# Hybrid attention and retention layers, a gated mixer, then routed experts

A Trainium2 kernel in Tile, and a series of changes to it. Each change is traced through the code, then its result is given.

Two layers run a feed-forward part and a mixer with retention heads and differential-attention heads over 272 positions; a second mixer block and a mixture of experts follow. The two layers' weight products split each fp32 operand into a high and a low part, and `mm3` adds three matmuls of those parts in PSUM. TensorE writes PSUM banks handed out by tag, ScalarE and VectorE read them into SBUF, GpSimd does SBUF elementwise work, and `load_w` brings weights by DMA from the sync queue. The generator `modulation` is stepped from `ffn` through `background`. Tile derives waits from the accesses to tiles, and a tile that needs a taken slot waits for the last access of the slot's former tile.

## The inputs

The reference program's inputs, by name, type and shape:

~~~text
x: float32 [1, 256, 1024]
meta_tokens: float32 [16, 1024]
ffn1_norm: float32 [2, 1024]
ffn1_w_gate: float32 [2, 1024, 2816]
ffn1_w_up: float32 [2, 1024, 2816]
ffn1_w_down: float32 [2, 2816, 1024]
mix_norm: float32 [2, 1024]
w_in: float32 [2, 1024, 3584]
ret_gn_w: float32 [2, 512]
diff_subln_w: float32 [2, 128]
diff_lambda_q1: float32 [2, 64]
diff_lambda_k1: float32 [2, 64]
diff_lambda_q2: float32 [2, 64]
diff_lambda_k2: float32 [2, 64]
w_out: float32 [2, 1024, 1024]
ffn2_norm: float32 [2, 1024]
ffn2_w_gate: float32 [2, 1024, 2816]
ffn2_w_up: float32 [2, 1024, 2816]
ffn2_w_down: float32 [2, 2816, 1024]
final_norm: float32 [1024]
c_2: float32 [1, 1024]
ctx_2: float32 [1, 256, 1024]
c_ctx_2: float32 [1024]
w_mod_2: float32 [1, 1024, 6144]
b_mod_2: float32 [1, 6144]
norm1_w_2: float32 [1, 1024]
w_in_2: float32 [1, 1024, 2560]
w_s_2: float32 [1, 4, 128, 128]
b_s_2: float32 [1, 4, 128]
q_norm_w_2: float32 [1, 64]
k_norm_w_2: float32 [1, 64]
hgrn_lb_logits_2: float32 [1, 2, 256]
hgrn_norm_w_2: float32 [1, 64]
w_out_2: float32 [1, 1024, 1024]
norm2_w_2: float32 [1, 1024]
w_grp_2: float32 [1, 1024, 4]
b_grp_2: float32 [1, 4]
w_exp_2: float32 [1, 1024, 32]
b_exp_2: float32 [1, 32]
w1_2: float32 [1, 32, 1024, 512]
w3_2: float32 [1, 32, 1024, 512]
w2_2: float32 [1, 32, 512, 1024]
~~~

## The kernel

This version passes the check below. Parts that the changes do not touch are left out, as marked.

~~~python
import math
from contextlib import ExitStack
import numpy as np
import concourse.bass as bass
import concourse.tile as tile
from concourse import mybir
F32 = mybir.dt.float32
F32R = mybir.dt.float32r
I32 = mybir.dt.int32
AF = mybir.ActivationFunctionType
ALU = mybir.AluOpType
AX = mybir.AxisListType
PSUM = bass.MemoryType.PSUM
P = 128
D = 1024
KC = D // P
SEQ = 256
NMETA = 16
T = SEQ + NMETA
DEPTH = 2
DFF = 2816
FC = DFF // P
DIN = 3584
EPS = 1e-6
HEADS = 4
TILES = ((16, 128), (144, 128), (0, 16))
def _rotation_tables():
    f = np.float32
    pos = np.arange(T, dtype=f)
    d = P
    angle = f(10000.0) ** (-np.linspace(0.0, 1.0, d // 2, dtype=f))
    fr = (pos[:, None] * angle[None, :]).astype(f)
    cos_r = np.repeat(np.cos(fr), 2, axis=1).T
    sin_r = np.repeat(np.sin(fr), 2, axis=1).T
    r = 16
    inv = f(500000.0) ** (-np.arange(0, r, 2, dtype=f) / f(r))
    fd = (pos[:, None] * inv[None, :]).astype(f)
    emb = np.concatenate([fd, fd], axis=1)
    cos_d = np.ones((64, T), f)
    sin_d = np.zeros((64, T), f)
    cos_d[:r] = np.cos(emb).T
    sin_d[:r] = np.sin(emb).T
    cos_d = np.concatenate([cos_d, cos_d])
    sin_d = np.concatenate([sin_d, sin_d])
    return np.concatenate([cos_r, sin_r, cos_d, sin_d], axis=1).astype(f)
def _rotation_matrices():
    pr = np.zeros((P, P), np.float32)
    for i in range(0, P, 2):
        pr[i + 1, i] = -1.0
        pr[i, i + 1] = 1.0
    pd = np.zeros((P, P), np.float32)
    for m in (0, 64):
        for i in range(8):
            pd[m + i + 8, m + i] = -1.0
            pd[m + i, m + i + 8] = 1.0
    return np.concatenate([pr, pd], axis=1)
def _decay():
    f = np.float32
    lg = np.log(f(1.0) - f(2.0) ** (f(-5.0) - np.arange(HEADS, dtype=f))).astype(f)
    rel = np.arange(T, dtype=f)[None, :] - np.arange(P, dtype=f)[:, None]
    out = np.zeros((P, HEADS, T), f)
    scale = f(P ** -0.5)
    for h in range(HEADS):
        out[:, h] = np.where(rel >= 0, np.exp(lg[h] * np.maximum(rel, 0)), 0).astype(f) * scale
    return out.reshape(P, HEADS * T)
def _tri():
    i = np.arange(P)
    return np.where(i[None, :] <= i[:, None], 0.0, -1e30).astype(np.float32)
def _sum_matrices():
    u = np.arange(P)[:, None]
# ... lines 71 to 81 left out
    out += [u <= t, u > t, u >= t, u < t, np.ones((P, P), bool)]
    return np.concatenate(out, axis=1).astype(np.float32)
def _level_masks():
    s_ = np.arange(P)[:, None]
    t = np.arange(P)[None, :]
    out = []
    for lv in range(LEVELS):
        bs = 2 << lv
        out.append((s_ // bs == t // bs) & (s_ // (bs // 2) != t // (bs // 2)))
    return np.concatenate(out, axis=1).astype(np.int32)
def _axial_tables():
    f = np.float32
    row = np.repeat(np.arange(4), 64).astype(f)
    col = np.tile(np.arange(64), 4).astype(f)
    inv = (f(1.0) / (f(10000.0) ** (np.arange(0, 32, 2, dtype=f) / f(32)))).astype(f)
    ang = np.stack([row[:, None] * inv, col[:, None] * inv], axis=1)
    cos, sin = np.cos(ang), np.sin(ang)
    c = np.stack([cos, cos], axis=2).reshape(SEQ, 64)
    s_ = np.stack([-sin, sin], axis=2).reshape(SEQ, 64)
    both = np.stack([c, s_]).reshape(2, 2, P, 64).transpose(2, 0, 1, 3)
    return np.ascontiguousarray(both.reshape(P, 256)).astype(f)
def _router_constants():
    iota = np.broadcast_to(np.arange(64, dtype=np.float32), (P, 64))
    rev = np.broadcast_to(np.concatenate([np.arange(4, 0, -1), np.arange(32, 0, -1)]).astype(np.float32), (P, 36))
    before = (np.arange(P)[:, None] < np.arange(P)[None, :]).astype(np.float32)
    return np.concatenate([iota, rev, before], axis=1)
LEVELS = 7
NPAIR = 16
CAP = 64
MOE_BUFS = 7
CONSTS = [
# ... lines 113 to 117 left out
    ("rot", _rotation_matrices),
    ("decay", _decay),
    ("tri", _tri),
    ("ident", lambda: np.eye(P, dtype=np.float32)),
]
PF = {}
def _pf_layout():
    o = 0
    for name, n in (("f1n0", 8), ("f1n1", 8), ("mxn0", 8), ("mxn1", 8), ("f2n0", 8), ("f2n1", 8),
                    ("fin", 8), ("n1w", 8), ("gn0", 4), ("gn1", 4), ("sub0", 1), ("sub1", 1),
                    ("c", 8), ("cctx", 8), ("hgw", 1)):
        PF[name] = (o, n)
        o += n
    return o
PF_N = _pf_layout()
class Kernel:
    def __init__(self, ctx, tc, A):
        self.ctx = ctx
        self.tc = tc
        self.nc = tc.nc
        self.A = A
    def pool(self, name, bufs=1, space=None, stack=None):
        kw = {} if space is None else {"space": space}
        return (stack or self.ctx).enter_context(self.tc.tile_pool(name=name, bufs=bufs, **kw))
    def setup(self):
        nc = self.nc
        cp = self.cp = self.pool("consts")
        self.pf = cp.tile([P, PF_N], F32, name="pf")
        nc.scalar.dma_start(self.pf, self.A["pf"])
        self.ident = cp.tile([P, P], F32, name="ident")
        nc.scalar.dma_start(self.ident, self.A["ident"])
        self.ones = cp.tile([P, P], F32, name="ones")
        nc.gpsimd.memset(self.ones, 1.0)
        self.inv_d = cp.tile([P, 1], F32, name="inv_d")
        nc.gpsimd.memset(self.inv_d, 1.0 / D)
        self.mhalf = cp.tile([P, 32], F32, name="mhalf")
        nc.gpsimd.memset(self.mhalf, -0.5)
        self.eps_col = cp.tile([P, 1], F32, name="eps_col")
        nc.gpsimd.memset(self.eps_col, EPS)
        self.blk64 = cp.tile([P, P], F32, name="blk64")
# ... lines 158 to 164 left out
        self.hT = pp.tile([P, KC, T], F32, name="hT", tag="hT")
        self.g2row = pp.tile([P, D], F32, name="g2row")
    def pfc(self, name, k=0):
        o, _ = PF[name]
        return self.pf[:, o + k:o + k + 1]
    def rsqrt(self, out, ms):
        n = ms.free_size() if hasattr(ms, "free_size") else int(np.prod(ms.shape[1:]))
        e = self.mhalf[:ms.shape[0], :n]
        self.nc.gpsimd.tensor_tensor(out, ms, e, op=ALU.pow)
    def load_w(self, src, n, cols=256):
        raw = self.wp.tile([P, n, cols], F32, name="raw", tag="raw", bufs=3)
        self.nc.sync.dma_start(raw, src)
        return raw
    def split_w(self, raw, c, n):
        nc = self.nc
        part = raw[:, :, c * P:(c + 1) * P]
        hi = self.wp.tile([P, n, P], F32R, name="whi", tag="whi", bufs=4)
        nc.scalar.activation(hi, part, AF.Copy)
        lo = self.wp.tile([P, n, P], F32R, name="wlo", tag="wlo", bufs=4)
        nc.vector.tensor_tensor(lo, part, hi.bitcast(F32), op=ALU.subtract)
        return hi, lo
    def mm3(self, out, wh, wl, xh, xl, first, last):
        nc = self.nc
        nc.tensor.matmul(out, wh, xh, start=first, stop=False)
        nc.tensor.matmul(out, wh, xl, start=False, stop=False)
        nc.tensor.matmul(out, wl, xh, start=False, stop=last)
    def norm_in(self, gname, lo, need=True):
        nc, T0 = self.nc, lo
        self.xh = self.st.tile([P, KC, T], F32R, name="xh", tag="xh")
        self.xl = self.st.tile([P, KC, T], F32R, name="xl", tag="xl")
        acc = self.sm.tile([P, T], F32, name="acc", tag="acc", bufs=1)
        for k in range(KC):
# ... lines 197 to 202 left out
            else:
                sq = self.sm.tile([P, T], F32, name="sq", tag="sq", bufs=2)
                nc.scalar.activation(sq[:, T0:], h, AF.Square)
                nc.gpsimd.tensor_tensor(acc[:, T0:], acc[:, T0:], sq[:, T0:], op=ALU.add)
        tiles = [(c, o, n) for c, (o, n) in enumerate(TILES) if o >= T0]
        ps = self.aux("nrm")
        for c, o, n in tiles:
            nc.tensor.matmul(ps[:n, c:c + 1], acc[:, o:o + n], self.inv_d, start=True, stop=True)
        ms = self.sm.tile([P, 3], F32, name="ms", tag="ms", bufs=2)
        rs = self.sm.tile([P, 3], F32, name="rs", tag="rs", bufs=2)
# ... lines 213 to 217 left out
        self.rs = rs
        ps2 = self.aux("rb")
        for c, o, n in tiles:
            dg = self.sm.tile([P, P], F32, name="dg", tag="dg", bufs=2)
            nc.vector.tensor_scalar(dg[:n, :n], self.ident[:n, :n], rs[:n, c:c + 1], None, op0=ALU.mult)
            nc.tensor.matmul(ps2[:, o:o + n], self.ones[:n, :], dg[:n, :n], start=True, stop=True)
        rb = self.sm.tile([P, T], F32, name="rb", tag="rb", bufs=2)
        nc.scalar.activation(rb[:, T0:], ps2[:, T0:T], AF.Copy)
        self.rb = rb
    def mm(self, name):
        return self.ps.tile([P, 512], F32, name=name, tag="mm", bufs=4)
    def aux(self, name):
        return self.ps.tile([P, 512], F32, name=name, tag="aux", bufs=2)
    def ffn(self, l, nm, T0):
        nc, N = self.nc, T - T0
        A = self.A
        wg = A[nm + "_w_gate"][l].rearrange("(k p) f -> p k f", p=P)
        wu = A[nm + "_w_up"][l].rearrange("(k p) f -> p k f", p=P)
        wd = A[nm + "_w_down"][l].rearrange("(k p) f -> p k f", p=P)
        ah = self.st.tile([P, FC, T], F32R, name="ah", tag="A")
        al = self.st.tile([P, FC, T], F32R, name="al", tag="B")
        xh, xl, rb = self.xh, self.xl, self.rb
        for f2 in range(FC // 2):
            s = slice(f2 * 256, f2 * 256 + 256)
            rg = self.load_w(wg[:, :, s], KC)
            ru = self.load_w(wu[:, :, s], KC)
            for c in range(2):
                f = 2 * f2 + c
                pp = []
                for raw in (rg, ru):
                    wh, wl = self.split_w(raw, c, KC)
                    ps = self.mm("pgu")
                    for k in range(KC):
                        self.mm3(ps[:, :N], wh[:, k], wl[:, k], xh[:, k, T0:], xl[:, k, T0:],
                                 k == 0, k == KC - 1)
                    pp.append(ps)
                g = self.sm.tile([P, T], F32, name="g", tag="g", bufs=2)
                nc.vector.tensor_tensor(g[:, :N], pp[0][:, :N], rb[:, T0:], op=ALU.mult)
                nc.scalar.activation(g[:, :N], g[:, :N], AF.Silu)
                u = self.sm.tile([P, T], F32, name="u", tag="u", bufs=2)
                nc.vector.tensor_tensor(u[:, :N], pp[1][:, :N], rb[:, T0:], op=ALU.mult)
                nc.gpsimd.tensor_tensor(u[:, :N], u[:, :N], g[:, :N], op=ALU.mult)
                nc.scalar.activation(ah[:, f, :N], u[:, :N], AF.Copy)
                nc.vector.tensor_tensor(al[:, f, :N], u[:, :N], ah[:, f, :N].bitcast(F32), op=ALU.subtract)
            self.background()
        for d2 in range(KC // 2):
            pp = [self.mm("pd"), self.mm("pd")]
            for k0, n in ((0, 8), (8, 8), (16, 6)):
                raw = self.load_w(wd[:, k0:k0 + n, d2 * 256:d2 * 256 + 256], n)
                for c in range(2):
                    wh, wl = self.split_w(raw, c, n)
                    for k in range(n):
                        kk = k0 + k
                        self.mm3(pp[c][:, :N], wh[:, k], wl[:, k], ah[:, kk, :N], al[:, kk, :N],
                                 kk == 0, kk == FC - 1)
            for c in range(2):
                d = 2 * d2 + c
                nc.vector.scalar_tensor_tensor(self.hT[:, d, T0:], pp[c][:, :N], 0.5, self.hT[:, d, T0:],
                                               op0=ALU.mult, op1=ALU.add)
            self.background()
    def background(self):
        next(self.mod, None)
    def mix(self, l, T0):
# ... lines 281 to 283 left out
        mixA = self.st.tile([P, FC, T], F32, name="mixA", tag="A")
        yhl = self.st.tile([P, FC, T], F32R, name="yhl", tag="B")
        vt = self.pp.tile([P, 2, 3, 512], F32, name="vt", tag="vt")
        tb = self.st.tile([P, 4, T], F32, name="tb", tag="tb")
        lam = self.lam[l]
        for i in range(4):
            nc.gpsimd.tensor_tensor(tb[:, i], self.tab[:, i], rb, op=ALU.mult)
        gs = mixA[:, 16:20]
        itiles = [x for x in enumerate(TILES) if x[1][0] >= T0]
        def project(col0, n, use):
            for c2 in range(n // 2):
                raw = self.load_w(w_in[:, :, col0 + c2 * 256:col0 + c2 * 256 + 256], KC)
                for c in range(2):
                    wh, wl = self.split_w(raw, c, KC)
                    ps = self.mm("pj")
                    for k in range(KC):
                        self.mm3(ps[:, :T], wh[:, k], wl[:, k], xh[:, k], xl[:, k], k == 0, k == KC - 1)
                    use(2 * c2 + c, ps)
        def use_gate(h, ps):
            g = self.sm.tile([P, T], F32, name="g", tag="g", bufs=2)
            nc.vector.tensor_tensor(g, ps[:, :T], rb, op=ALU.mult)
            nc.scalar.activation(g, g, AF.Silu)
            nc.gpsimd.tensor_scalar(gs[:, h], g, self.pfc("gn%d" % l, h), None, op0=ALU.mult)
        def use_rot(base, kind):
            def use(h, ps):
                qs = self.sm.tile([P, T], F32, name="u", tag="u", bufs=2)
                nc.scalar.activation(qs, ps[:, :T], AF.Copy)
                pr = self.aux("rot")
                nc.tensor.matmul(pr[:, :T], self.rot[:, kind * P:(kind + 1) * P], qs, start=True, stop=True)
                t1 = self.sm.tile([P, T], F32, name="sq", tag="sq", bufs=2)
                nc.gpsimd.tensor_tensor(t1, qs, tb[:, 2 * kind], op=ALU.mult)
                t2 = self.sm.tile([P, T], F32, name="g", tag="g", bufs=2)
                nc.vector.tensor_tensor(t2, pr[:, :T], tb[:, 2 * kind + 1], op=ALU.mult)
                nc.vector.tensor_tensor(mixA[:, base + h], t1, t2, op=ALU.add)
            return use
        def use_v(kind):
            def use(h, ps):
                qs = self.sm.tile([P, T], F32, name="u", tag="u", bufs=2)
                nc.scalar.activation(qs, ps[:, :T], AF.Copy)
                pt = self.aux("vtp")
                for c, (o, n) in enumerate(TILES):
                    nc.tensor.transpose(pt[:n, c * P:(c + 1) * P], qs[:, o:o + n], self.ident)
                for c, (o, n) in enumerate(TILES):
                    nc.scalar.activation(vt[:n, kind, c, h * P:(h + 1) * P], pt[:n, c * P:(c + 1) * P],
                                         AF.Copy, scale=rs[:n, c:c + 1])
            return use
        def diff_head(h):
            q = mixA[:, h]
            k = mixA[:, 4 + h]
            for c, (o, n) in itiles:
                nk = o + n
                ps = self.ps.tile([P, 2, 512], F32, name="sc", tag="sc", bufs=1)
                for m in range(2):
                    r = slice(64 * m, 64 * m + 64)
                    nc.tensor.matmul(ps[:n, m, :nk], q[r, o:o + n], k[r, :nk], start=True, stop=True)
                dg = ps[:n, :, o:o + n]
                nc.vector.tensor_tensor(dg, dg, self.tri[:n, None, :n].to_broadcast([n, 2, n]), op=ALU.add)
                mx = self.sm.tile([P, 4], F32, name="mx", tag="mx", bufs=3)
                nc.vector.tensor_reduce(mx[:n, 0:2], ps[:n, :, :nk], axis=AX.X, op=ALU.max)
                nc.vector.tensor_scalar(mx[:n, 2:4], mx[:n, 0:2], -0.125, None, op0=ALU.mult)
                pr = self.sm.tile([P, 2, T], F32, name="pr", tag="pr", bufs=2)
                sm = self.sm.tile([P, 4], F32, name="ssum", tag="ssum", bufs=3)
                for m in range(2):
                    nc.scalar.activation(pr[:n, m, :nk], ps[:n, m, :nk], AF.Exp, bias=mx[:n, 2 + m:3 + m],
                                         scale=0.125, accum_out=sm[:n, m:m + 1])
                nc.vector.reciprocal(sm[:n, 2:4], sm[:n, 0:2])
                nc.vector.tensor_scalar(pr[:n, 1, :nk], pr[:n, 1, :nk], sm[:n, 3:4], lam[:n],
                                        op0=ALU.mult, op1=ALU.mult)
                nc.vector.scalar_tensor_tensor(pr[:n, 0, :nk], pr[:n, 0, :nk], sm[:n, 2:3], pr[:n, 1, :nk],
                                               op0=ALU.mult, op1=ALU.subtract)
                js = [(jc, jo, jn) for jc, (jo, jn) in enumerate(TILES) if jo <= o]
                pt = self.aux("atp")
                aT = self.sm.tile([P, 3 * P], F32, name="aT", tag="aT", bufs=2)
                for jc, jo, jn in js:
                    nc.tensor.transpose(pt[:jn, jc * P:jc * P + n], pr[:n, 0, jo:jo + jn], self.ident[:n, :n])
                if c == 1:
                    nc.scalar.activation(aT[:, 0:256], pt[:, 0:256], AF.Copy)
# ... lines 361 to 363 left out
                po = self.mm("po")
                for i, (jc, jo, jn) in enumerate(js):
                    nc.tensor.matmul(po[:n, :P], aT[:jn, jc * P:jc * P + n], vt[:jn, 1, jc, h * P:(h + 1) * P],
                                     start=i == 0, stop=i == len(js) - 1)
                st2 = self.sm.tile([P, 4], F32, name="st2", tag="st2", bufs=2)
                junk = self.sm.tile([P, P], F32, name="junk", tag="dg", bufs=2)
                nc.scalar.activation(junk[:n], po[:n, :P], AF.Square, accum_out=st2[:n, 0:1])
                nc.vector.tensor_scalar(st2[:n, 1:2], st2[:n, 0:1], 1.0 / P, EPS, op0=ALU.mult, op1=ALU.add)
                self.rsqrt(st2[:n, 2:3], st2[:n, 1:2])
                on = self.sm.tile([P, P], F32, name="on", tag="on", bufs=2)
                nc.vector.tensor_scalar(on[:n], po[:n, :P], st2[:n, 2:3], 1.0 - self.lambda_init[l],
                                        op0=ALU.mult, op1=ALU.mult)
                pt = self.aux("otp")
                nc.tensor.transpose(pt[:, :n], on[:n], self.ident[:n, :n])
                sw = self.pfc("sub%d" % l)
# ... lines 379 to 382 left out
        SOFF = {2: 0, 0: 272, 1: 528}
        def ret_head(h):
            q = mixA[:, 8 + h]
            k = mixA[:, 12 + h]
            sT = self.sm.tile([P, 656], F32, name="sT", tag="sT", bufs=2)
            for c, (o, n) in enumerate(TILES):
                i0 = max(o, T0)
                w = T - i0
                f0 = SOFF[c] + i0 - o
                ps = self.mm("rsc")
                nc.tensor.matmul(ps[:n, :w], k[:, o:o + n], q[:, i0:], start=True, stop=True)
                nc.vector.tensor_tensor(sT[:n, f0:f0 + w], ps[:n, :w],
                                        self.decay[:n, h * T + i0 - o:h * T + i0 - o + w], op=ALU.mult)
            for c, (o, n) in itiles:
                js = [(jc, jo, jn) for jc, (jo, jn) in enumerate(TILES) if jo <= o]
                po = self.mm("ro")
                for i, (jc, jo, jn) in enumerate(js):
                    f0 = SOFF[jc] + o - jo
                    nc.tensor.matmul(po[:n, :P], sT[:jn, f0:f0 + n], vt[:jn, 0, jc, h * P:(h + 1) * P],
                                     start=i == 0, stop=i == len(js) - 1)
                bs = self.sm.tile([P, 12], F32, name="bs", tag="bs", bufs=2)
                nc.vector.bn_stats(bs[:n, 0:6], po[:n, :P])
                nc.vector.bn_aggr(bs[:n, 6:8], bs[:n, 0:6])
                nc.vector.tensor_scalar(bs[:n, 8:9], bs[:n, 7:8], EPS, None, op0=ALU.add)
                self.rsqrt(bs[:n, 9:10], bs[:n, 8:9])
                on = self.sm.tile([P, P], F32, name="on", tag="on", bufs=2)
                nc.vector.tensor_scalar(on[:n], po[:n, :P], bs[:n, 6:7], bs[:n, 9:10],
                                        op0=ALU.subtract, op1=ALU.mult)
                pt = self.aux("rtp")
                nc.tensor.transpose(pt[:, :n], on[:n], self.ident[:n, :n])
                y = self.sm.tile([P, P], F32, name="y", tag="dg", bufs=2)
# ... lines 414 to 430 left out
        for d2 in range(KC // 2):
            raw = self.load_w(w_out[:, :, d2 * 256:d2 * 256 + 256], KC)
            for c in range(2):
                wh, wl = self.split_w(raw, c, KC)
                ps = self.mm("pw")
                for i, k in enumerate(order):
                    self.mm3(ps[:, T0:T], wh[:, k], wl[:, k], yhl[:, k, T0:], yhl[:, 8 + k, T0:],
# ... lines 438 to 440 left out
    def block1(self, stop=None, skip=False):
        nc, A = self.nc, self.A
        with ExitStack() as s:
            self.gp = self.pool("gp", stack=s)
            self.st = self.pool("st", stack=s)
            self.sm = self.pool("sm", stack=s)
            self.ps = self.pool("ps", space=PSUM, stack=s)
# ... lines 448 to 455 left out
            self.tab = self.st.tile([P, 4, T], F32, name="tab")
            nc.scalar.dma_start(self.tab, A["tab"].rearrange("p (i t) -> p i t", i=4))
            self.rot = self.st.tile([P, 2 * P], F32, name="rot")
            nc.scalar.dma_start(self.rot, A["rot"])
            self.tri = self.st.tile([P, P], F32, name="tri")
            nc.scalar.dma_start(self.tri, A["tri"])
            self.decay = self.st.tile([P, HEADS * T], F32, name="decay")
            nc.scalar.dma_start(self.decay, A["decay"])
            lq = self.st.tile([P, DEPTH, 4, 64], F32, name="lq")
# ... lines 465 to 467 left out
            for l in range(DEPTH):
                lt = self.st.tile([P, 6], F32, name="lam%d" % l)
                pr = self.sm.tile([P, 2, 64], F32, name="lpr", tag="dg", bufs=2)
                nc.vector.tensor_tensor(pr, lq[:, l, 0:2], lq[:, l, 2:4], op=ALU.mult)
                nc.vector.tensor_reduce(lt[:, 0:2], pr, axis=AX.X, op=ALU.add)
                nc.scalar.activation(lt[:, 2:4], lt[:, 0:2], AF.Exp)
                nc.vector.tensor_tensor(lt[:, 4:5], lt[:, 2:3], lt[:, 3:4], op=ALU.subtract)
                nc.vector.tensor_scalar(lt[:, 5:6], lt[:, 4:5], self.lambda_init[l], None, op0=ALU.add)
                self.lam.append(lt[:, 5:6])
            for l in range(DEPTH):
                T0 = NMETA if l == DEPTH - 1 else 0
                self.norm_in("f1n%d" % l, 0)
                self.ffn(l, "ffn1", 0)
# ... lines 481 to 492 left out
    def dump(self):
        self.nc.sync.dma_start(self.A["dump"].rearrange("(k p) t -> p k t", p=P), self.hT)
    def modulation(self):
        nc, A = self.nc, self.A
        w_mod = A["w_mod_2"]
        sc = self.cp.tile([P, 16], F32, name="silu_c")
        o = PF["c"][0]
        nc.scalar.activation(sc, self.pf[:, o:o + 16], AF.Silu)
        self.mcol = self.cp.tile([P, 4, KC], F32, name="mcol")
        self.mrow = self.dp.tile([4, 1, D], F32, name="mrow")
        for part in range(6):
            both = part < 2
            accs = []
            for i in range(2 if both else 1):
                acc = self.gp.tile([P, D], F32, name="macc", tag="macc%d" % i, bufs=1)
# ... lines 508 to 510 left out
            for k in range(KC):
                raw = self.gp.tile([P, D], F32, name="mraw", tag="mraw", bufs=2)
# ... lines 513 to 517 left out
            if both:
                for i, acc in enumerate(accs):
                    ps = self.aux("mc")
                    for k in range(KC):
                        nc.tensor.matmul(ps[:, k:k + 1], acc[:, k * P:(k + 1) * P], self.ones[:, 0:1],
                                         start=True, stop=True)
                    nc.vector.tensor_copy(self.mcol[:, 2 * i + part], ps[:, :KC])
            else:
                row = self.gp.tile([1, D], F32, name="mrow_sb", tag="macc1", bufs=1)
                for h in range(2):
                    ps = self.aux("mr")
                    nc.tensor.matmul(ps, self.ones, accs[0][:, h * 512:(h + 1) * 512], start=True, stop=True)
                    nc.scalar.activation(row[:, h * 512:(h + 1) * 512], ps[0:1, :], AF.Copy)
                nc.gpsimd.dma_start(self.mrow[part - 2], row)
            yield
    def split_k(self, raw, kh):
        nc = self.nc
        part = raw[:, 4 * kh:4 * kh + 4, :]
        hi = self.wp.tile([P, 4, 256], F32R, name="whi", tag="whi", bufs=4)
        nc.scalar.activation(hi, part, AF.Copy)
        lo = self.wp.tile([P, 4, 256], F32R, name="wlo", tag="wlo", bufs=4)
        nc.vector.tensor_tensor(lo, part, hi.bitcast(F32), op=ALU.subtract)
        return hi, lo
# ... lines 541 to 553 left out
    def bank(self, name):
        return self.ps.tile([P, 512], F32, name=name, tag="bk", bufs=6)
    def row_rstd(self, acc, name):
        nc = self.nc
        ps = self.bank("nrm")
        for c in range(2):
            nc.tensor.matmul(ps[:, c:c + 1], acc[:, c * P:(c + 1) * P], self.inv_d, start=True, stop=True)
        ms = self.sm.tile([P, 4], F32, name="ms", tag="ms", bufs=2)
        nc.vector.tensor_scalar(ms[:, 0:2], ps[:, 0:2], EPS, None, op0=ALU.add)
        self.rsqrt(ms[:, 2:4], ms[:, 0:2])
        ps2 = self.bank("rb")
        for c in range(2):
            dg = self.sm.tile([P, P], F32, name="dg", tag="dg", bufs=2)
            nc.vector.tensor_scalar(dg, self.ident, ms[:, 2 + c:3 + c], None, op0=ALU.mult)
            nc.tensor.matmul(ps2[:, c * P:(c + 1) * P], self.ones, dg, start=True, stop=True)
        rb = self.sm.tile([P, SEQ], F32, name="rb", tag="rb", bufs=2)
        nc.scalar.activation(rb, ps2[:, :SEQ], AF.Copy)
        return rb
    def sum_squares(self, src, name):
        nc = self.nc
        acc = self.sm.tile([P, SEQ], F32, name="acc", tag="acc", bufs=2)
        for k in range(KC):
            if k == 0:
                nc.scalar.activation(acc, src(k), AF.Square)
            else:
                sq = self.sm.tile([P, SEQ], F32, name="sq", tag="sq", bufs=2)
                nc.scalar.activation(sq, src(k), AF.Square)
                nc.gpsimd.tensor_tensor(acc, acc, sq, op=ALU.add)
        return acc
    def modulate(self, src, sc, sh, hi, lo, rb):
        nc = self.nc
        for k in range(KC):
            t = self.sm.tile([P, SEQ], F32, name="mt", tag="mt", bufs=2)
            nc.vector.scalar_tensor_tensor(t, src(k), sc[:, k:k + 1], rb, op0=ALU.mult, op1=ALU.mult)
            nc.scalar.activation(hi[:, k], t, AF.Identity, bias=sh[:, k:k + 1])
            nc.vector.scalar_tensor_tensor(lo[:, k], t, sh[:, k:k + 1], hi[:, k].bitcast(F32),
                                           op0=ALU.add, op1=ALU.subtract)
    def w2_block(self, col0):
        w = self.A["w_in_2"][0].rearrange("(k p) f -> p k f", p=P)
        return self.load_w(w[:, :, col0:col0 + 256], KC)
    def gate(self, z, name):
        nc = self.nc
        a = self.sm.tile([P, 2, 256], F32, name="ga", tag="t2", bufs=10)
# ... lines 597 to 599 left out
        lf = self.sm.tile([P, 2, 256], F32, name="glf", tag="t2", bufs=10)
        nc.vector.scalar_tensor_tensor(lf, z, 0.0, a, op0=ALU.min, op1=ALU.subtract)
        hi = self.xp.tile([P, 2, 256], F32R, name="lfh" + name, tag="lfh" + name[1])
        nc.scalar.activation(hi, lf, AF.Copy)
        lo = self.xp.tile([P, 2, 256], F32R, name="lfl" + name, tag="lfl" + name[1])
        nc.vector.tensor_tensor(lo, lf, hi.bitcast(F32), op=ALU.subtract)
        k = self.xp.tile([P, 2, 256], F32, name="k" + name, tag="gk" + name[1])
# ... lines 607 to 609 left out
    def head_rstd(self, src, n, bufs=2):
        nc = self.nc
        sq = self.sm.tile([P, 2, n * 64], F32, name="hsq", tag="t2", bufs=10)
        nc.scalar.activation(sq, src, AF.Square)
        ss = self.sm.tile([P, 2, 2 * n], F32, name="hss", tag="hss", bufs=2)
        nc.vector.tensor_reduce(ss[:, :, :n], sq.rearrange("p a (h d) -> p a h d", d=64), axis=AX.X, op=ALU.add)
        nc.vector.tensor_scalar(ss[:, :, :n], ss[:, :, :n], 1.0 / 64, EPS, op0=ALU.mult, op1=ALU.add)
        nc.gpsimd.tensor_tensor(ss[:, :, n:], ss[:, :, :n],
                                self.mhalf[:, :2 * n].rearrange("p (a n) -> p a n", a=2), op=ALU.pow)
        return ss[:, :, n:]
    def normed_heads(self, src, n):
        nc = self.nc
        rs = self.head_rstd(src, n)
        qn = self.sm.tile([P, 2, n * 64], F32, name="qn", tag="t2", bufs=10)
        for tt in range(2):
            nc.vector.tensor_tensor(qn[:, tt].rearrange("p (h d) -> p h d", d=64),
                                    src[:, tt].rearrange("p (h d) -> p h d", d=64),
                                    rs[:, tt, :, None].to_broadcast([P, n, 64]), op=ALU.mult)
        return qn
    def rope(self, qn, n, tab):
        nc = self.nc
        t1 = self.sm.tile([P, 2, n * 64], F32, name="rt1", tag="t2", bufs=10)
        t2 = self.sm.tile([P, 2, n * 64], F32, name="rt2", tag="t2", bufs=10)
        for tt in range(2):
            nc.gpsimd.tensor_tensor(t1[:, tt].rearrange("p (h d) -> p h d", d=64),
                                    qn[:, tt].rearrange("p (h d) -> p h d", d=64),
                                    tab[:, 0, tt, None, :].to_broadcast([P, n, 64]), op=ALU.mult)
            q5 = qn[:, tt].rearrange("p (h a f d) -> p h a f d", a=2, f=2, d=16)
            o5 = t2[:, tt].rearrange("p (h a f d) -> p h a f d", a=2, f=2, d=16)
            s5 = tab[:, 1, tt].rearrange("p (a f d) -> p a f d", a=2, f=2)
            for f in range(2):
                nc.vector.tensor_tensor(o5[:, :, :, f], q5[:, :, :, 1 - f],
                                        s5[:, None, :, f].to_broadcast([P, n, 2, 16]), op=ALU.mult)
        return t1, t2
    def block2(self, stop=None):
        nc, A = self.nc, self.A
        with ExitStack() as s:
            self.xp = xp = self.pool("xp", stack=s)
            self.sm = sm = self.pool("xs", stack=s)
            self.ps = self.pool("xps", space=PSUM, stack=s)
            self.mixer(stop)
    def mixer(self, stop):
        nc, A, xp, sm = self.nc, self.A, self.xp, self.sm
        NS = (4 * LEVELS + 5) * P
        sums = xp.tile([P, NS], F32R, name="sums", tag="sums")
# ... lines 655 to 660 left out
        lmask = xp.tile([P, LEVELS, P], I32, name="lmask")
        nc.scalar.dma_start(lmask, A["lmask"].rearrange("p (l t) -> p l t", l=LEVELS))
        ax = sm.tile([P, 2, 2, 64], F32, name="ax", tag="ax", bufs=1)
        nc.scalar.dma_start(ax, A["axial"].rearrange("p (c t d) -> p c t d", c=2, t=2))
        pb = xp.tile([P, 168], F32, name="pb")
        nc.scalar.dma_start(pb, A["pb"])
        w_sT = xp.tile([P, 4, P], F32, name="w_sT")
        nc.scalar.dma_start(w_sT, A["w_sT"].rearrange("p (h t) -> p h t", h=4))
        tabs = []
        for i, name in enumerate(("tabq", "tabk")):
            w = pb[:, 64 * i:64 * i + 64]
            t = xp.tile([P, 2, 2, 64], F32, name=name)
# ... lines 673 to 681 left out
        am = xp.tile([P, 2, KC], F32, name="am")
# ... lines 683 to 686 left out
        cT = xp.tile([P, KC, SEQ], F32, name="cT", tag="cT")
        nc.scalar.dma_start(cT, A["ctxT"].rearrange("(k p) t -> p k t", p=P))
        rbc = self.row_rstd(self.sum_squares(lambda k: cT[:, k], "c"), "c")
        xh = xp.tile([P, KC, SEQ], F32R, name="chi", tag="xh")
        xl = xp.tile([P, KC, SEQ], F32R, name="clo", tag="xl")
        self.modulate(lambda k: cT[:, k], am[:, 1], self.mcol[:, 2], xh, xl, rbc)
        kT = xp.tile([P, 2, 2 * SEQ], F32, name="kT")
        vB = xp.tile([P, 4, P], F32, name="vB")
        def keys(ps, jt0, ctxt):
            nc.scalar.activation(vB[:, jt0:jt0 + 2], ps[:, :, 128:256], AF.Copy)
            kn = self.normed_heads(ps[:, :, 0:128], 2)
            kd = sm.tile([P, 2, 2, 2, 64], F32, name="kd", tag="t2", bufs=10)
# ... lines 699 to 717 left out
        vc = xp.tile([P, 2, 256], F32, name="vc", tag="vc")
        nc.scalar.activation(vc, vps, AF.Copy)
        s0 = []
        for d, (hi, lo, kk) in enumerate((gf, gb)):
# ... lines 722 to 728 left out
            kw = sm.tile([P, 2, 256], F32, name="kw", tag="t2", bufs=10)
# ... lines 730 to 736 left out
            st = xp.tile([P, 2, P], F32, name="s0_%d" % d)
# ... lines 738 to 744 left out
        xT = xp.tile([P, KC, SEQ], F32, name="xT", tag="cT")
# ... lines 746 to 748 left out
        xh = xp.tile([P, KC, SEQ], F32R, name="xhi", tag="xh")
        xl = xp.tile([P, KC, SEQ], F32R, name="xlo", tag="xl")
        self.modulate(lambda k: xT[:, k], am[:, 0], self.mcol[:, 0], xh, xl, rb2)
        self.xtok = self.pp.tile([P, 2, D], F32, name="xtok", tag="vt")
# ... lines 753 to 758 left out
        qg = xp.tile([P, 4, SEQ], F32, name="qg")
# ... lines 760 to 771 left out
        vC = xp.tile([P, 2, 256], F32, name="vC", tag="vc")
        nc.scalar.activation(vC, vps, AF.Copy)
        keys(self.tok_major(self.w2_block(1024), xh, xl), 0, False)
        qT8 = xp.tile([P, 4, SEQ], F32, name="qT8")
# ... lines 776 to 787 left out
        ug = xp.tile([P, 2, 256], F32, name="ug")
        nc.scalar.activation(ug, ups, AF.Gelu_apprx_tanh)
        vg = xp.tile([P, 2, 256], F32, name="vg")
        nc.scalar.activation(vg, vps, AF.Gelu_apprx_tanh)
        yh = xp.tile([P, KC, SEQ], F32R, name="yh", tag="xh")
        yl = xp.tile([P, KC, SEQ], F32R, name="yl", tag="xl")
        kfb = []
        for kk, name in ((kf, "kfT"), (kb, "kbT")):
# ... lines 796 to 800 left out
            t = xp.tile([P, 2, SEQ], F32, name=name)
# ... lines 802 to 804 left out
        ksum = sm.tile([P, 2, SEQ], F32, name="ksum", tag="t2", bufs=10)
        nc.gpsimd.tensor_tensor(ksum, kfT, kbT, op=ALU.add)
        S = xp.tile([P, 2, 2, 2, SEQ], F32, name="S", tag="cT")
        def scores(stat, mov):
            ps = self.ps.tile([P, 2, 512], F32, name="hs", tag="bk2", bufs=1)
            for p in range(2):
                r = slice(64 * p, 64 * p + 64)
                for c in range(2):
                    nc.tensor.matmul(ps[:, p, c * P:(c + 1) * P], stat[r, c], mov[r, c], start=True, stop=True)
            return ps[:, :, 0:256].rearrange("p a (c t) -> p a c t", c=2)
# ... lines 815 to 819 left out
        for lv in range(LEVELS):
            bs = 2 << lv
            for tt in range(2):
# ... lines 823 to 831 left out
                W = sm.tile([P, 2, 256], F32, name="W", tag="t2", bufs=10)
# ... lines 833 to 843 left out
        for name, tt, w2, m in (("f0", 0, (fh, fl), sums[:, tail:tail + 256]),
# ... lines 845 to 853 left out
            W = sm.tile([P, 2, 256], F32, name="Wt" + name, tag="t2", bufs=10)
            nc.scalar.activation(W[:, :, :n], pe[:, :, :n], AF.Exp)
            Wt[name] = W
        tot = sm.tile([P, 2, 2], F32, name="tot", tag="tot", bufs=1)
        nc.vector.tensor_copy(tot[:, 0], Wt["f0"][:, :, P - 1])
        nc.vector.tensor_copy(tot[:, 1], Wt["b1"][:, :, 0])
        af = sm.tile([P, 2, SEQ], F32, name="af", tag="t2", bufs=10)
        ab = sm.tile([P, 2, SEQ], F32, name="ab", tag="t2", bufs=10)
# ... lines 862 to 877 left out
        oT = sm.tile([P, 2, SEQ], F32, name="oT", tag="t2", bufs=10)
# ... lines 879 to 889 left out
        sq = sm.tile([P, 2, SEQ], F32, name="osq", tag="t2", bufs=10)
# ... lines 891 to 893 left out
        rr = sm.tile([P, 2, SEQ], F32, name="orr", tag="t2", bufs=10)
# ... lines 895 to 900 left out
        for c in range(4):
            py = self.bank("py")
            for p in range(2):
                r = slice(64 * p, 64 * p + 64)
                kv = c // 2
                pT = sm.tile([P, 4, SEQ], F32, name="pT", tag="pT", bufs=2)
                for tt in range(2):
                    ps = self.bank("sc")
                    nc.tensor.matmul(ps, qT8[r, c, tt * P:(tt + 1) * P], kT[r, kv], start=True, stop=True)
                    mx = sm.tile([P, 4], F32, name="mx", tag="mx", bufs=3)
                    nc.vector.tensor_reduce(mx[:, 0:1], ps, axis=AX.X, op=ALU.max)
                    nc.vector.tensor_scalar(mx[:, 1:2], mx[:, 0:1], -0.125, None, op0=ALU.mult)
                    pe = sm.tile([P, 512], F32, name="pe", tag="t2", bufs=10)
# ... lines 914 to 928 left out
        ya = sm.tile([P, 2, 256], F32, name="ya", tag="t2", bufs=10)
# ... lines 930 to 941 left out
        rows = xp.tile([P, 4, D], F32, name="rows", tag="sums")
# ... lines 943 to 945 left out
        n2 = sm.tile([P, D], F32, name="n2", tag="pT", bufs=2)
# ... lines 947 to 950 left out
        ss = sm.tile([P, 2, 8], F32, name="ss2", tag="ss2", bufs=1)
        for b in range(4):
            bs_ = slice(b * 256, b * 256 + 256)
            ps = self.tok_major(self.load_w(w_out[:, :, bs_], KC), yh, yl, (6, 7, 2, 3, 4, 5, 0, 1))
            for tt in range(2):
                t = sm.tile([P, 256], F32, name="xr", tag="rb", bufs=2)
# ... lines 957 to 959 left out
                junk = sm.tile([P, 256], F32, name="junk", tag="sq", bufs=2)
# ... lines 961 to 964 left out
        self.h2 = self.pp.tile([P, 2, D], F32, name="h2", tag="hT")
# ... lines 966 to 975 left out
    def moe(self):
        nc, tc, A = self.nc, self.tc, self.A
        with ExitStack() as s:
# ... lines 979 to 983 left out
            GB = 2
# ... lines 985 to 992 left out
            with tc.If(self.most > CAP):
                with tc.For_i(0, NPAIR, 1) as iv:
                    rg = self.sm.tile([P, 2, 2, 2], F32, name="rg", tag="rg", bufs=1)
# ... lines 996 to 1011 left out
    def ebank(self, name, tag="bk", bufs=2):
        return self.ps.tile([P, 512], F32, name=name, tag=tag, bufs=bufs)
    def route(self):
        nc, A, ep, sm = self.nc, self.A, self.ep, self.sm
        wr = ep.tile([P, KC, 36], F32, name="wr")
        nc.scalar.dma_start(wr, A["w_route"].rearrange("(k p) e -> p k e", p=P))
        pb = ep.tile([P, 36], F32, name="pbr")
        nc.scalar.dma_start(pb, A["pb"][:, 132:168])
        cst = ep.tile([P, 64 + 36 + P], F32, name="cst")
        nc.scalar.dma_start(cst, A["rcst"])
        self.iota, rev, before = cst[:, 0:64], cst[:, 64:100], cst[:, 100:100 + P]
        self.h2h = ep.tile([P, 2, D], F32R, name="h2h")
        self.h2l = ep.tile([P, 2, D], F32R, name="h2l")
# ... lines 1025 to 1027 left out
        hT = sm.tile([P, KC, SEQ], F32, name="h2T", tag="xg", bufs=2)
# ... lines 1029 to 1036 left out
        L = sm.tile([P, 2, 36], F32, name="L", tag="L", bufs=1)
# ... lines 1038 to 1044 left out
        def t(n):
            cnt[0] += 1
            return sm.tile([P, 2, n], F32, name="r%d" % cnt[0], tag="r%d" % cnt[0], bufs=1)
        tt_ = nc.vector.tensor_tensor
        def first_max(x, n, mx):
            nc.vector.tensor_reduce(mx, x, axis=AX.X, op=ALU.max)
            o = t(n)
            tt_(o, x, b3(mx[:, :, None], n), op=ALU.is_equal)
            rv = rev[:, 0:4] if n == 4 else rev[:, 4:36]
            tt_(o, o, rv[:, None, :].to_broadcast([P, 2, n]), op=ALU.mult)
            m2 = t(1)
            nc.vector.tensor_reduce(m2[:, :, 0], o, axis=AX.X, op=ALU.max)
            tt_(o, o, b3(m2, n), op=ALU.is_equal)
            return o
# ... lines 1059 to 1077 left out
        M = t(32)
        tt_(M, o1, o2, op=ALU.add)
        self.gate_te = ep.tile([P, 2, 32], F32, name="gate_te")
# ... lines 1081 to 1089 left out
        self.place = ep.tile([P, 2, 32], F32, name="place")
        nc.vector.tensor_scalar(M, M, 1.0, -1e4, op0=ALU.subtract, op1=ALU.mult)
        tt_(self.place, pr[:, 0:2, :32], M, op=ALU.add)
        mx = sm.tile([P, 1], F32, name="mxc", tag="mxc", bufs=1)
        nc.vector.tensor_reduce(mx, pr[:, 2, :32], axis=AX.X, op=ALU.max)
        mi = ep.tile([P, 1], I32, name="mi")
        nc.vector.tensor_copy(mi, mx)
        self.most = nc.values_load(mi[0:1, 0:1], min_val=0, max_val=SEQ)
        self.rg_dram = self.dp.tile([NPAIR, P, 2, 2, 2], F32, name="rg_dram")
# ... lines 1099 to 1102 left out
    def gather(self, e0, ne, r, place=None):
# ... lines 1104 to 1107 left out
        pick = sm.tile([P, 2, n], F32R, name="pick", tag="pick", bufs=2)
        for tt in range(2):
            pl = place[:, tt]
            if r:
                pr = sm.tile([P, 2], F32, name="plr", tag="plr", bufs=2)
# ... lines 1113 to 1117 left out
        xg = sm.tile([P, KC, n], F32, name="xg", tag="xg", bufs=2)
# ... lines 1119 to 1125 left out
    def pair(self, xg, pick, gate, src):
        nc, sm = self.nc, self.sm
        half = lambda j: slice(CAP * j, CAP * j + CAP)
        def load(ap, kk, n):
            w = self.mw.tile([P, 4096 // (n * 2), n], F32, name="ew", tag="ew", bufs=MOE_BUFS)
            rows = ap.rearrange("(k p) f -> p k f", p=P)
            self.nc.sync.dma_start(w, rows[:, kk * w.shape[1]:(kk + 1) * w.shape[1]])
            return w
        pg = sm.tile([P, 2, P], F32, name="pg", tag="pg", bufs=2)
# ... lines 1135 to 1141 left out
        pgT = sm.tile([P, SEQ], F32, name="pgT", tag="pgT", bufs=2)
# ... lines 1143 to 1153 left out
        h = sm.tile([P, 512], F32, name="h", tag="h", bufs=2)
# ... lines 1155 to 1159 left out
        hT = sm.tile([P, 4, P], F32, name="hTe", tag="hTe", bufs=2)
# ... lines 1161 to 1169 left out
        y = sm.tile([P, D], F32, name="y", tag="y", bufs=2)
# ... lines 1171 to 1179 left out
def body(tc, A, stop=None, skip1=False):
    with ExitStack() as ctx:
        k = Kernel(ctx, tc, A)
        k.setup()
        k.block1(stop, skip1)
        if stop is None or isinstance(stop, str):
            k.block2(stop)
        if stop is None:
            k.moe()
# ... lines 1189 to 1217 left out
def kernel(**inputs):
# ... lines 1219 to 1222 left out
    for name, a in host_arrays(inputs).items():
        arrays["in_%s_dram" % name] = a
        A[name] = nc.dram_tensor("in_%s_dram" % name, a.shape, mybir.dt.from_np(a.dtype), kind="ExternalInput").ap()
    A["out"] = nc.dram_tensor("out_0_dram", (1, SEQ, D), F32, kind="ExternalOutput").ap()
# ... lines 1227 to 1231 left out
~~~

## The check

Each version is built for the chip and then run in the instruction-level simulator with its race detector on. The run must end, and the outputs must be finite and agree with the reference within bounds. A version can fail by a data race (a PSUM bank conflict among them), a semaphore race, a deadlock, NaN or inf, wrong values, a read of memory that it has not written, or a refusal by the build. The simulator fills memory that was never written with NaN and refuses most reads of bytes that still belong to an earlier tile. Tile gives a tile its slot at its first write; tiles of one tag take their slots in the order in which the code first writes them, while other ready work may be reordered; a deadlock over slots is found when the kernel is built.

## Change 1, to the kernel above

~~~diff
--- before.py
+++ after.py
@@ -225,9 +225,11 @@
         nc.scalar.activation(rb[:, T0:], ps2[:, T0:T], AF.Copy)
         self.rb = rb
     def mm(self, name):
-        return self.ps.tile([P, 512], F32, name=name, tag="mm", bufs=4)
+        return self.ps.tile([P, 512], F32, name=name, tag="mm", bufs=3)
+    def pbank(self, name, tag):
+        return self.ps.tile([P, 512], F32, name=name, tag=tag, bufs=1)
     def aux(self, name):
-        return self.ps.tile([P, 512], F32, name=name, tag="aux", bufs=2)
+        return self.pbank(name, "ot")
     def ffn(self, l, nm, T0):
         nc, N = self.nc, T - T0
         A = self.A
~~~

The change cuts the `mm` tag from four PSUM slots to three and moves every `aux` tile from a two-slot tag to a one-slot tag, `ot`, through a new helper `pbank`. Two things are to be checked: whether every `aux` tile has its last read before the next one's first write without waiting on it, and whether `ffn` and `mix` never need more than three `mm` tiles live at once.

In `norm_in`, the lines after `ps2 = self.aux("rb")` read no PSUM tile but `ps2`, so every read of `nrm` stands earlier in the code, and `rb` is copied out in the same call. `rot` is read by the product into `t2`, `vtp` by the copies into `vt`, and `atp` by the copies into `aT` that feed `po`. `otp` and `rtp` are reached through `pt`, which the next trip binds anew. `mc` and `mr` are copied before `yield`, and `ffn` holds no `aux` tile when it calls `background`. A reader waits only on earlier lines, so the wait for `ot` points backward and closes no circle.

`ffn` holds two `pgu` tiles, both read before the next `f`, or two `pd` tiles, both read before the next `d2`. In `mix`, `project` hands each `pj` straight to `use`, `rsc` is read into `sT`, and `po` and `ro` into `on`; the output product fills one `pw` at a time, and its name `ps` is bound anew on each `c`. Two live tiles fit three slots. The banks are 3 for `mm`, 1 for `ot` and 2 for `sc`, six of the eight the Trainium skill's PSUM page gives.

Verdict: it passes the check.

Result: the version passed the check.

## Change 2, on top of change 1

~~~diff
--- before.py
+++ after.py
@@ -31,7 +31,8 @@
     angle = f(10000.0) ** (-np.linspace(0.0, 1.0, d // 2, dtype=f))
     fr = (pos[:, None] * angle[None, :]).astype(f)
     cos_r = np.repeat(np.cos(fr), 2, axis=1).T
-    sin_r = np.repeat(np.sin(fr), 2, axis=1).T
+    sin_r = np.repeat(np.sin(fr), 2, axis=1).T.copy()
+    sin_r[0::2] *= -1
     r = 16
     inv = f(500000.0) ** (-np.arange(0, r, 2, dtype=f) / f(r))
     fd = (pos[:, None] * inv[None, :]).astype(f)
@@ -40,20 +41,11 @@
     sin_d = np.zeros((64, T), f)
     cos_d[:r] = np.cos(emb).T
     sin_d[:r] = np.sin(emb).T
+    sin_d[:r // 2] *= -1
     cos_d = np.concatenate([cos_d, cos_d])
     sin_d = np.concatenate([sin_d, sin_d])
     return np.concatenate([cos_r, sin_r, cos_d, sin_d], axis=1).astype(f)
-def _rotation_matrices():
-    pr = np.zeros((P, P), np.float32)
-    for i in range(0, P, 2):
-        pr[i + 1, i] = -1.0
-        pr[i, i + 1] = 1.0
-    pd = np.zeros((P, P), np.float32)
-    for m in (0, 64):
-        for i in range(8):
-            pd[m + i + 8, m + i] = -1.0
-            pd[m + i, m + i + 8] = 1.0
-    return np.concatenate([pr, pd], axis=1)
+PARTNER = ([i ^ 1 for i in range(32)], [i ^ 8 if i < 16 else i for i in range(32)])
 def _decay():
     f = np.float32
     lg = np.log(f(1.0) - f(2.0) ** (f(-5.0) - np.arange(HEADS, dtype=f))).astype(f)
@@ -115,7 +107,6 @@
     ("rcst", _router_constants),
     ("axial", _axial_tables),
     ("tab", _rotation_tables),
-    ("rot", _rotation_matrices),
     ("decay", _decay),
     ("tri", _tri),
     ("ident", lambda: np.eye(P, dtype=np.float32)),
@@ -308,14 +299,11 @@
             nc.gpsimd.tensor_scalar(gs[:, h], g, self.pfc("gn%d" % l, h), None, op0=ALU.mult)
         def use_rot(base, kind):
             def use(h, ps):
-                qs = self.sm.tile([P, T], F32, name="u", tag="u", bufs=2)
-                nc.scalar.activation(qs, ps[:, :T], AF.Copy)
-                pr = self.aux("rot")
-                nc.tensor.matmul(pr[:, :T], self.rot[:, kind * P:(kind + 1) * P], qs, start=True, stop=True)
-                t1 = self.sm.tile([P, T], F32, name="sq", tag="sq", bufs=2)
-                nc.gpsimd.tensor_tensor(t1, qs, tb[:, 2 * kind], op=ALU.mult)
-                t2 = self.sm.tile([P, T], F32, name="g", tag="g", bufs=2)
-                nc.vector.tensor_tensor(t2, pr[:, :T], tb[:, 2 * kind + 1], op=ALU.mult)
+                t2 = self.sm.tile([P, T], F32, name="u", tag="u", bufs=2)
+                nc.vector.stream_shuffle(t2, ps[:, :T], PARTNER[kind])
+                t1 = self.sm.tile([P, T], F32, name="g", tag="g", bufs=2)
+                nc.vector.tensor_tensor(t1, ps[:, :T], tb[:, 2 * kind], op=ALU.mult)
+                nc.gpsimd.tensor_tensor(t2, t2, tb[:, 2 * kind + 1], op=ALU.mult)
                 nc.vector.tensor_tensor(mixA[:, base + h], t1, t2, op=ALU.add)
             return use
         def use_v(kind):
@@ -354,7 +342,7 @@
                 nc.vector.scalar_tensor_tensor(pr[:n, 0, :nk], pr[:n, 0, :nk], sm[:n, 2:3], pr[:n, 1, :nk],
                                                op0=ALU.mult, op1=ALU.subtract)
                 js = [(jc, jo, jn) for jc, (jo, jn) in enumerate(TILES) if jo <= o]
-                pt = self.aux("atp")
+                pt = self.pbank("atp", "tp")
                 aT = self.sm.tile([P, 3 * P], F32, name="aT", tag="aT", bufs=2)
                 for jc, jo, jn in js:
                     nc.tensor.transpose(pt[:jn, jc * P:jc * P + n], pr[:n, 0, jo:jo + jn], self.ident[:n, :n])
@@ -363,7 +351,7 @@
                 elif c == 0:
                     nc.scalar.activation(aT[:, 0:P], pt[:, 0:P], AF.Copy)
                 nc.scalar.activation(aT[:16, 256:256 + n], pt[:16, 256:256 + n], AF.Copy)
-                po = self.mm("po")
+                po = self.pbank("po", "po")
                 for i, (jc, jo, jn) in enumerate(js):
                     nc.tensor.matmul(po[:n, :P], aT[:jn, jc * P:jc * P + n], vt[:jn, 1, jc, h * P:(h + 1) * P],
                                      start=i == 0, stop=i == len(js) - 1)
@@ -397,7 +385,7 @@
                                         self.decay[:n, h * T + i0 - o:h * T + i0 - o + w], op=ALU.mult)
             for c, (o, n) in itiles:
                 js = [(jc, jo, jn) for jc, (jo, jn) in enumerate(TILES) if jo <= o]
-                po = self.mm("ro")
+                po = self.pbank("ro", "po")
                 for i, (jc, jo, jn) in enumerate(js):
                     f0 = SOFF[jc] + o - jo
                     nc.tensor.matmul(po[:n, :P], sT[:jn, f0:f0 + n], vt[:jn, 0, jc, h * P:(h + 1) * P],
@@ -457,8 +445,6 @@
                 return
             self.tab = self.st.tile([P, 4, T], F32, name="tab")
             nc.scalar.dma_start(self.tab, A["tab"].rearrange("p (i t) -> p i t", i=4))
-            self.rot = self.st.tile([P, 2 * P], F32, name="rot")
-            nc.scalar.dma_start(self.rot, A["rot"])
             self.tri = self.st.tile([P, P], F32, name="tri")
             nc.scalar.dma_start(self.tri, A["tri"])
             self.decay = self.st.tile([P, HEADS * T], F32, name="decay")
~~~

The change replaces the rotation matmul in `use_rot` with `stream_shuffle` and signed sine tables, and gives `atp` and the `po`/`ro` tiles one-slot PSUM tags. Two things are to be checked: whether `PARTNER` and the signed tables reproduce the old matrices on all 128 partitions, and whether the PSUM tags fit eight banks with each one-slot tile released before its successor's first write.

A matmul yields `lhsT.T @ rhs`, as the Trainium skill's TensorE page states, so `pr[i + 1, i] = -1.0` put minus row i+1 into even row i, and `pr[i, i + 1] = 1.0` put plus row i into row i+1. `i ^ 1` fetches those partners in each 32-row group, and `sin_r[0::2] *= -1` carries the minus. `pd` paired i with i+8 from rows 0 and 64; `i ^ 8` does the same, and `sin_d[:r // 2] *= -1` negates rows 0–7, repeated at 64–71. Rows 32–47 and 96–111 are swapped too, but their `sin_d` is zero, as their `pd` columns were. Both lists are their own inverse, so all 128 rows agree.

The tags take 3 banks for `mm`, 2 for `sc` and 1 each for `ot`, `tp` and `po`: exactly eight. `atp` is copied into `aT` before `po` is built. `po` and `ro` are last read by the `tensor_scalar` that writes `on`, ahead of the next trip's first matmul in the code. Each slot wait therefore depends only on earlier lines and is met.

Verdict: it passes the check.

Result: the version passed the check.

## Change 3, on top of change 2

~~~diff
--- before.py
+++ after.py
@@ -41,7 +41,6 @@
     sin_d = np.zeros((64, T), f)
     cos_d[:r] = np.cos(emb).T
     sin_d[:r] = np.sin(emb).T
-    sin_d[:r // 2] *= -1
     cos_d = np.concatenate([cos_d, cos_d])
     sin_d = np.concatenate([sin_d, sin_d])
     return np.concatenate([cos_r, sin_r, cos_d, sin_d], axis=1).astype(f)
~~~

The change deletes the line that negates the first `r // 2` rows of `sin_d` in `_rotation_tables`. Two things are to be checked: whether rows 0 to 7 of each 64-row group still receive the negative partner term that the rotation requires, and whether `sin_d` is zero on every row that `PARTNER[1]` swaps outside the 16 rotated rows of each group.

`use_rot` with `kind` 1 forms `tb[:, 2] * x[i] + tb[:, 3] * x[PARTNER[1][i]]`, and `nc.vector.tensor_tensor(mixA[:, base + h], t1, t2, op=ALU.add)` only adds. Nothing in `stream_shuffle` or `PARTNER` holds a sign, so the table must. With a = position times frequency, a rotation needs x[i]·cos a − x[i+8]·sin a on rows 0–7 and x[i]·cos a + x[i−8]·sin a on rows 8–15. `sin_d[:r] = np.sin(emb).T` now leaves plus sin a on both halves. Rows 0–7 and 64–71 get the partner term with the wrong sign.

`sin_d` starts as zeros and is filled only for rows 0–15 of 64. `PARTNER[1]` also swaps rows 32–47 and 96–111, but zero multiplies them, so this place holds.

The sign does not cancel between q and k. For positions with angles a and b, the pair's matrix product has sin(a+b) off the diagonal and cos(a−b) on it, where a rotation gives ±sin(a−b). Scores stop depending on relative position alone; the softmax weights, the mixer output and `hT` come out wrong.

Verdict: it gives wrong values.

Result: the version gave wrong values.

~~~text
output 0 (1, 256, 1024): relative error 5.123e-01 (under 2e-2 is asked for); farthest at (0, 51, 736): -39.15370559692383 for 47.81779861450195
~~~

## Change 4, on top of change 2

~~~diff
--- before.py
+++ after.py
@@ -351,7 +351,7 @@
                 elif c == 0:
                     nc.scalar.activation(aT[:, 0:P], pt[:, 0:P], AF.Copy)
                 nc.scalar.activation(aT[:16, 256:256 + n], pt[:16, 256:256 + n], AF.Copy)
-                po = self.pbank("po", "po")
+                po = self.mm("po")
                 for i, (jc, jo, jn) in enumerate(js):
                     nc.tensor.matmul(po[:n, :P], aT[:jn, jc * P:jc * P + n], vt[:jn, 1, jc, h * P:(h + 1) * P],
                                      start=i == 0, stop=i == len(js) - 1)
~~~

The change takes the `po` tile of `diff_head` from the three-slot `mm` tag, leaving the one-slot `po` tag to the `ro` tiles of `ret_head`. Two things are to be checked: whether `po` can always get an `mm` slot without a circular wait among the `pj`, `rsc` and `po` tiles, and whether `po` keeps its bank from its first matmul until the read that writes `on`.

`project` fills one `pj` and hands it to `use`, which reads it before the next is filled. `ret_head` reads each `rsc` into `sT` in the same trip. `diff_head` reads `po` by `AF.Square` and by the `tensor_scalar` into `on`, before any other `mm` tile is requested. One such tile is live at a time, against three slots. A fourth first write waits at most for the readers of one of the three earlier tiles, which stand earlier in the code and depend on earlier lines only: the second read of `po` needs `st2` through `rsqrt` and an `on` slot, whose former tile was last read by an earlier transpose. Tiles of one tag are first written in code order, so the earliest unfinished line always finds its slot free, and no circle forms.

A `[P, 512]` F32 tile is 2048 bytes per partition, one whole bank. `start=i == 0` clears written-bits in that bank only, as the Trainium skill's PSUM page states, so a matmul for another `mm` tile cannot disturb the sum over `js`. The slot is released only after both reads. The total stays at 3 + 1 + 1 + 1 + 2 = 8 banks.

Verdict: it passes the check.

Result: the version passed the check.

## Change 5, on top of change 2

~~~diff
--- before.py
+++ after.py
@@ -342,7 +342,7 @@
                 nc.vector.scalar_tensor_tensor(pr[:n, 0, :nk], pr[:n, 0, :nk], sm[:n, 2:3], pr[:n, 1, :nk],
                                                op0=ALU.mult, op1=ALU.subtract)
                 js = [(jc, jo, jn) for jc, (jo, jn) in enumerate(TILES) if jo <= o]
-                pt = self.pbank("atp", "tp")
+                pt = self.aux("atp")
                 aT = self.sm.tile([P, 3 * P], F32, name="aT", tag="aT", bufs=2)
                 for jc, jo, jn in js:
                     nc.tensor.transpose(pt[:jn, jc * P:jc * P + n], pr[:n, 0, jo:jo + jn], self.ident[:n, :n])
~~~

The change takes the `atp` tile of `diff_head` from `aux`, so it shares the single `ot` slot with `otp`, `rtp`, `vtp` and the other `aux` tiles. Two things are to be checked: whether the copies into `aT` finish reading `atp` without depending on a later `ot` tile, and whether no other `aux` tile still has pending reads that wait on `atp` when `atp` is first written.

The copies into `aT` read only `pt`, and the matmuls into `po` read `aT`. `pt = self.aux("otp")` comes after `po`, `st2` and `on`, and its transpose reads `on`, which is computed from `po`. The chain runs from `atp` through `aT`, `po` and `on` to `otp`, so `otp` waits for the copies and never the reverse. The columns copied are all written by this tile's transposes: for `c` 0, 0–127 and 256–383 on 16 rows; for `c` 1, 0–255 and the same 16 rows; for `c` 2, 256–271 on 16 rows. No leftover bytes of the slot are read.

`vtp` is copied into `vt` inside its `use` call. The `rb` tile is copied inside `norm_in`, and `mc` and `mr` before `yield`. `otp` and `rtp` are held by a local `pt`, and the next trip's `atp` or `rtp` binds that name to a fresh tile. None of these reads takes a value from a later `atp`, so the one `ot` slot comes free for it. With `tp` gone the banks are 3 + 1 + 1 + 2 = 7.

Verdict: it passes the check.

Result: the version passed the check.
